# A change to a kernel

A Trainium2 kernel in Tile. Each change is traced through the code before it is run; then its result is given, and at the end why.

## The inputs

From the reference program:

~~~python
D_MODEL = 1024
BATCH = 1
SEQ = 512
DEPTH = 1
MLA_HEADS = 8
MLA_Q_LORA = 256
MLA_KV_LORA = 128
MLA_NOPE = 64
MLA_ROPE = 32
MLA_V = 64
MLA_QK = MLA_NOPE + MLA_ROPE
MLA_WIDTH = MLA_HEADS * MLA_V
ROPE_THETA = 10000.0
FOX_HEADS = 8
FOX_HEAD_DIM = 64
FOX_WIDTH = FOX_HEADS * FOX_HEAD_DIM
Q_BLOCK = 128
IN_SPLIT_SIZES = (MLA_Q_LORA, MLA_KV_LORA, MLA_ROPE, FOX_WIDTH, FOX_WIDTH, FOX_WIDTH, FOX_HEADS, D_MODEL, D_MODEL)
IN_COLS = MLA_Q_LORA + MLA_KV_LORA + MLA_ROPE + 3 * FOX_WIDTH + FOX_HEADS + 2 * D_MODEL
N_EXPERTS = 64
N_GROUPS = 8
TOPK_GROUPS = 4
TOP_K = 6
D_EXPERT = 256
D_SHARED = 256
ROUTED_SCALE = 2.5
EXPERT_BLOCK = 128
N_MOD = 6
NORM_EPS = 1e-6
NEG_INF = -1e30
HEAD_DIM = 64
H_NSA = 4
H_DIL = 6
H_SB = 6
DIL_PAIRS = ((128, 1), (512, 4), (2048, 16))
N_DIL_GROUPS = len(DIL_PAIRS)
H_PER_DIL = H_DIL // N_DIL_GROUPS
CMP_LEN = 32
CMP_STRIDE = 16
CMP_HIDDEN = 128
SEL_BLOCK = 64
SEL_TOPK = 16
WIN_NSA = 512
D_FF = 4 * D_MODEL
RMS_EPS = 1e-6
def setup_inputs(seed=0):
    out = dict(first_inputs(seed))
    for name, value in second_inputs(seed + 1).items():
        if name != "x":
            out[name + "_2"] = value
    return out
def setup_inputs(seed=0):
    import zlib
    import numpy as np
    out = dict(_drawn_inputs(seed))
    spreads = {}
    factors = {'g_mix_norm': 3.141,
     'g_q_lat': 8.0,
     'g_kv_lat': 6.682,
     'norm_mix_2': 4.624,
     'norm_mlp_2': 3.387,
     'qk_gain_nsa_2': 8.0,
     'qk_gain_dil_2': 8.0,
     'cmp_pe_2': 2.871}
    for name, (base, spread) in spreads.items():
        noise = np.random.default_rng([zlib.crc32(name.encode()), seed]).standard_normal(out[name].shape)
        drawn = base * np.exp(spread * noise) if base else spread * noise
        out[name] = jnp.asarray(drawn.astype(out[name].dtype))
    for name, factor in factors.items():
        out[name] = (out[name] * factor).astype(out[name].dtype)
    return out
~~~

## The kernel

This version passes the check below. Parts that the changes do not touch are left out, as marked.

~~~python
import math
from contextlib import ExitStack
import numpy as np
import concourse.bass as bass
import concourse.tile as tile
from concourse import mybir
from concourse.bass import ds
from concourse._compat import with_exitstack
F32 = mybir.dt.float32
F32R = mybir.dt.float32r
BF = mybir.dt.bfloat16
I32 = mybir.dt.int32
# ... lines 13 to 16 left out
T, D, NCH = 512, 1024, 4
KC = D // 128
NEG = -1e30
EPS = 1e-6
def const_table():
# ... lines 22 to 27 left out
    pos = np.arange(T, dtype=np.float32)
# ... lines 29 to 38 left out
    for g, (w, r) in enumerate(((128, 1), (512, 4), (2048, 16))):
# ... lines 40 to 43 left out
class Split:
    def __init__(self, hi, lo):
        self.hi, self.lo = hi, lo
class Kern:
    def __init__(self, ctx, tc, I, out):
        self.ctx, self.tc, self.nc, self.I, self.out = ctx, tc, tc.nc, I, out
        self.keep = ctx.enter_context(tc.tile_pool(name="keep", bufs=1))
        self.wp = ctx.enter_context(tc.tile_pool(name="wp", bufs=1))
        self.ps = ctx.enter_context(tc.tile_pool(name="ps", bufs=1, space=bass.MemoryType.PSUM))
    RAW, HALF = 2048, 1024
    NHI, NLO = 3, 3
    def raw(self, n):
        return self.rp.tile([128, self.RAW], F32, name="raw", bufs=self.nraw)[:, :n]
    def hilo(self, n):
        hi = self.wp.tile([128, self.HALF], F32R, name="whi", bufs=self.NHI)[:, :n]
        lo = self.wp.tile([128, self.HALF], F32R, name="wlo", bufs=self.NLO)[:, :n]
        return hi, lo
    def acc(self, name="acc"):
        return self.ps.tile([128, 512], F32, name=name, tag="acc", bufs=4)
    def sps(self, name="s"):
        return self.ps.tile([128, 512], F32, name=name, tag="s", bufs=2)
    def tps(self, name="t"):
        return self.ps.tile([128, 512], F32, name=name, tag="t", bufs=2)
    def split(self, src, hi, lo):
        self.nc.scalar.activation(hi, src, AF.Copy)
        self.nc.vector.tensor_tensor(lo, src, hi.bitcast(F32), op=OP.subtract)
# ... lines 70 to 72 left out
    def load_w(self, w, c0, n, k0=0, nk=KC):
        r = self.raw(nk * n).rearrange("p (k n) -> p k n", n=n)
        self.nc.sync.dma_start(r, w.rearrange("(k p) n -> p k n", p=128)[:, k0:k0 + nk, c0:c0 + n])
        return r
    def split_w(self, r):
        _, nk, n = r.shape
        hi, lo = self.hilo(nk * n)
        hi = hi.rearrange("p (k n) -> p k n", n=n)
        lo = lo.rearrange("p (k n) -> p k n", n=n)
        self.split(r, hi, lo)
        return Split(hi, lo)
# ... lines 84 to 88 left out
    def stream(self, w, c0, n, nk=KC, k0=0):
        r = self.load_w(w, c0, n, k0, nk)
        h = min(nk, self.HALF // n)
        parts = [self.split_w(r[:, j:j + h]) for j in range(0, nk, h)]
        class B:
            def hi(_, k, s):
                return parts[k // h].hi[:, k % h, s]
            def lo(_, k, s):
                return parts[k // h].lo[:, k % h, s]
        return B()
    def proj(self, out, wb, s, act, nk=KC, k0=0, nk_total=None):
# ... lines 100 to 105 left out
    def consts(self):
        nc, keep, I = self.nc, self.keep, self.I
        self.cst = keep.tile([128, 8], F32, name="cst")
        nc.sync.dma_start(self.cst, I["cst"][:, :8])
        with self.tc.tile_pool(name="cs", bufs=1) as tp:
# ... lines 111 to 118 left out
            self.before = keep.tile([128, 128], BF, name="before")
# ... lines 120 to 129 left out
        at = 0
# ... lines 131 to 143 left out
    def mod_first(self, pool, between):
        nc, I = self.nc, self.I
        condb = pool.tile([128, KC, 32], F32, name="condb", tag="w2k", bufs=4)
        nc.vector.tensor_copy(condb, self.cond[:, :, None].to_broadcast([128, KC, 32]))
# ... lines 148 to 153 left out
        for k in range(KC):
            if k == KC - 2:
                between()
            r = self.load_w(I["w_mod"][0], 0, 2048, k, 1)
            for g in range(4):
                self.mod_last = nc.tensor.matmul(p[32 * g:32 * g + 32], condb[:, k, :], r[:, 0, g * 512:(g + 1) * 512],
                                 start=False, stop=(k == KC - 1))
# ... lines 161 to 168 left out
    def mod_steps(self, j, acc):
        nc, I = self.nc, self.I
        w = I["w_mod"][0]
        def step(q):
            if q == 0:
                nc.gpsimd.memset(acc, 0.0)
                nc.sync.dma_start(acc[0:1, :], I["b_mod"][:, j * D:(j + 1) * D])
            r = self.load_w(w, j * D, D, 2 * q, 2)
# ... lines 177 to 196 left out
    def rstd(self, srcs, st, scr, width=D, after=None):
        nc, n = self.nc, len(srcs)
        for j, src in enumerate(srcs):
# ... lines 200 to 222 left out
    def causal_pair(self, wk, qs, ks, vs, o):
        nc = self.nc
        PTs = []
        for hs in range(2):
            PT = wk.tile([128, 4, 512], F32, name="PT", tag="PT", bufs=2)
            PTs.append(PT)
            for i in range(NCH):
                n = (i + 1) * 128
                s = self.sps()
                nc.tensor.matmul(s[:, :n], qs[hs][:, i * 128:n], ks[hs][:, :n], start=True, stop=False)
# ... lines 233 to 237 left out
        for kb in range(NCH):
            for hs in range(2):
                nc.tensor.matmul(po[hs * 64:(hs + 1) * 64, kb * 128:], vs[hs](kb), PTs[hs][:, kb, kb * 128:],
                                 start=(kb == 0), stop=(kb == NCH - 1))
        self.split(po, o.hi, o.lo)
# ... lines 243 to 245 left out
    def rope_tables(self, pool):
# ... lines 247 to 257 left out
        for name, off in (("cos", 0.25), ("sin", 0.0)):
# ... lines 259 to 270 left out
            outs.append(r)
# ... lines 272 to 274 left out
    def phase_a(self, ffn):
        nc, tc, I = self.nc, self.tc, self.I
        self.modd = tc.dram_tile([4, D], F32, name="modd")
        right = ExitStack()
        self.rp, self.nraw = right.enter_context(tc.tile_pool(name="ar", bufs=1, side="right")), 3
        hp = right.enter_context(tc.tile_pool(name="ah", bufs=1, side="right"))
        hT = Split(hp.tile([128, KC, T], F32R, name="hh", tag="hh"), hp.tile([128, KC, T], F32R, name="hl", tag="hl"))
# ... lines 282 to 289 left out
        for i in range(NCH):
            xi = unit("x").rearrange("p a n -> p (a n)")
            nc.sync.dma_start(xi, I["x"][0, i * 128:(i + 1) * 128, :])
            xs.append(xi)
# ... lines 294 to 299 left out
        def lat_load(h):
# ... lines 301 to 303 left out
            lraw.append(r)
# ... lines 305 to 316 left out
        scc = ap.tile([128, KC], F32, name="scc")
        nc.vector.scalar_tensor_tensor(scc, mc[:, 8:16], 1.0, self.cols[:, g0:g0 + KC], op0=OP.add, op1=OP.mult)
        for k in range(KC):
# ... lines 320 to 328 left out
            self.split(f, hT.hi[:, k, :], hT.lo[:, k, :])
        ql = ap.tile([128, 4, T], F32R, name="ql", tag="o0")
        kl = ap.tile([128, 4, T], F32R, name="kl", tag="o1")
        qlat = Split(ql[:, 0:2], ql[:, 2:4])
        kvlat = Split(kl[:, 0:1], kl[:, 1:2])
        ps = [self.acc() for _ in range(NCH)]
        for kk in range(KC):
            wb, k = lat_w(kk // 2), kk % 2
            for c in range(NCH):
                cc = slice(c * 128, (c + 1) * 128)
                self.mm3(ps[c][:, :NL], hT.hi[:, kk, cc], hT.lo[:, kk, cc], wb.hi[:, k], wb.lo[:, k],
                         kk == 0, kk == KC - 1)
# ... lines 341 to 360 left out
        for j, (o, jo, gn, gj) in enumerate(((qlat, 0, "g_q_lat", 0), (qlat, 1, "g_q_lat", 1), (kvlat, 0, "g_kv_lat", 0))):
# ... lines 362 to 366 left out
            self.split(f, o.hi[:, jo, :], o.lo[:, jo, :])
# ... lines 368 to 373 left out
        sel = ap.tile([64, 96], F32, name="sel")
        nc.vector.memset(sel, 0.0)
        nc.vector.tensor_copy(sel[0:32, 64:96], self.ident[0:32, 0:32])
        nc.vector.tensor_scalar(sel[32:64, 80:96], self.ident[32:64, 32:48], -1.0, None, op0=OP.mult)
        nc.vector.tensor_scalar(sel[32:64, 64:80], self.ident[32:64, 48:64], -1.0, None, op0=OP.mult)
        pk = self.tps()
        nc.tensor.matmul(pk[:96], sel, t12, start=True, stop=True)
# ... lines 381 to 407 left out
        def fox_qk(g, parts=(0, 1)):
            for tl, base, F, row in [((fqt, 416, Fp, 64), (fkt, 928, Fn, 65))[j] for j in parts]:
                wb = self.stream(w, base + g * 256, 256)
                for j in range(2):
                    t = unit("fx")
                    tl.append(t)
# ... lines 414 to 417 left out
                    self.proj(p, wb, slice(j * 128, (j + 1) * 128), hT)
# ... lines 419 to 424 left out
        for k in range(2):
            hi, lo = self.hilo(768 + 256)
            src = wq[:, k, :]
            self.split(src, hi[:, :768], lo[:, :768])
# ... lines 429 to 431 left out
            self.split(s4[:, :, 80:96], h4[:, :, 0:16], l4[:, :, 0:16])
            self.split(s4[:, :, 64:80], h4[:, :, 16:32], l4[:, :, 16:32])
            wqs.append(Split(hi, lo))
        wkv = self.load_w(I["w_kv_up"][0], 0, 1024, 0, 1)
        hi, lo = self.hilo(1024)
        s3 = wkv[:, 0, :].rearrange("p (h a n) -> p a h n", h=8, a=2)
        for a in range(2):
            s = slice(a * 512, (a + 1) * 512)
            self.split(s3[:, a], hi[:, s].rearrange("p (h n) -> p h n", n=64), lo[:, s].rearrange("p (h n) -> p h n", n=64))
        khv = Split(hi, lo)
        q_t, k_t, v_t = [], [], []
        px = None
        for pr in range(4):
# ... lines 445 to 451 left out
            q_t.append(qt)
            k_t.append(kt)
# ... lines 454 to 476 left out
            if pr % 2:
                v_t.append(unit("vm").rearrange("p a (b n) -> p (a b) n", n=256))
# ... lines 479 to 484 left out
        om = Split(ap.tile([128, 4, T], F32R, name="omh", tag="o0"), ap.tile([128, 4, T], F32R, name="oml", tag="o1"))
        of = Split(ap.tile([128, 4, T], F32R, name="ofh", tag="o2"), ap.tile([128, 4, T], F32R, name="ofl", tag="o3"))
        def heads_of(qt, kt, vt, pr, n, o):
            self.causal_pair(ap, [qt[pr][:n, u, :] for u in range(2)], [kt[pr][:n, u, :] for u in range(2)],
                             [lambda kb, j=pr % 2 * 2 + u: vt[pr // 2][:, kb, j * 64:(j + 1) * 64] for u in range(2)],
                             Split(o.hi[:, pr, :], o.lo[:, pr, :]))
        def mla_pair(pr):
            heads_of(q_t, k_t, v_t, pr, 96, om)
        def fox_v(g):
            wb = self.stream(w, 1440 + g * 256, 256)
            fv = unit("fv").rearrange("p a (b n) -> p (a b) n", n=256)
            fvt.append(fv)
            for c in range(NCH):
                p = self.acc()
                cc = slice(c * 128, (c + 1) * 128)
                for k in range(KC):
                    self.mm3(p[:, :256], hT.hi[:, k, cc], hT.lo[:, k, cc], wb.hi(k, ar), wb.lo(k, ar),
                             k == 0, k == KC - 1)
# ... lines 503 to 506 left out
        def gates(b):
            t = unit("gt")
            gt.append(t)
            wb = self.stream(w, 1960 + b * 256, 256)
            for j in range(2):
                p = self.acc()
                self.proj(p, wb, slice(j * 128, (j + 1) * 128), hT)
                nc.scalar.activation(t[:, j, :], p, AF.Tanh, scale=0.5)
        mods = []
        for j in range(2, 6):
            acc = []
            def first(q, j=j, acc=acc):
                if not acc:
                    acc.extend(self.mod_steps(j, ap.tile([128, D], F32, name="macc")))
                acc[q]()
            mods += [lambda q=q, f=first: f(q) for q in range(4)]
        def mod_some(n):
            for _ in range(n):
                mods.pop(0)()
# ... lines 526 to 555 left out
        mg = Split(hp.tile([128, KC, T], F32R, name="mgh", tag="hh"), hp.tile([128, KC, T], F32R, name="mgl", tag="hl"))
# ... lines 557 to 569 left out
                nc.vector.tensor_tensor(f, f, f2, op=OP.add)
                nc.scalar.activation(mg.hi[:, m, :], f, AF.Copy, scale=0.5)
                nc.vector.scalar_tensor_tensor(mg.lo[:, m, :], f, 0.5, mg.hi[:, m, :].bitcast(F32),
                                               op0=OP.mult, op1=OP.subtract)
        att.close()
        self.open_mid()
        if ffn:
            self.open_head()
        xr = self.xres
        with tc.tile_pool(name="wo", bufs=1, side="right") as wo:
            mgate = wo.tile([128, D], F32, name="mgate")
            for half in range(2):
                ps = [self.acc() for _ in range(4)]
                for kk in range(KC):
                    if kk % 2 == 0:
                        r = self.load_w(I["w_out"][0], 0, D, kk, 2)
                    if half == 0 and kk == 4:
                        self.rowcast(mgate, self.modd[0:1, :])
                        for i in range(NCH):
                            nc.sync.dma_start(xr[:, i, :], I["x"][0, i * 128:(i + 1) * 128, :])
                        self.ffn_mod(wo)
                    wb = self.split_w(r[:, kk % 2:kk % 2 + 1])
                    for c in range(2):
                        cc = slice((2 * half + c) * 128, (2 * half + c + 1) * 128)
                        for n in range(2):
                            s = slice(n * 512, (n + 1) * 512)
                            self.mm3(ps[2 * c + n], mg.hi[:, kk, cc], mg.lo[:, kk, cc], wb.hi[:, 0, s], wb.lo[:, 0, s],
                                     kk == 0, kk == KC - 1)
                for c in range(2):
                    for n in range(2):
                        s = slice(n * 512, (n + 1) * 512)
                        f = wo.tile([128, 512], F32, name="of", bufs=2)
                        nc.vector.tensor_tensor(f, ps[2 * c + n], mgate[:, s], op=OP.mult)
                        x = xr[:, 2 * half + c, s]
                        nc.vector.tensor_tensor(x, x, f, op=OP.add)
                if ffn:
                    self.ffn_norm(half)
        right.close()
    def open_mid(self):
        self.mid = self.ctx.enter_context(self.tc.tile_pool(name="mid", bufs=1))
        self.xres = self.mid.tile([128, NCH, D], F32, name="xres")
        self.mods = ExitStack()
        mp = self.mods.enter_context(self.tc.tile_pool(name="mods", bufs=1))
        self.gff = mp.tile([128, D], F32, name="gff")
    def ffn_mod(self, pool):
        g = pool.tile([128, D], F32, name="gfn")
        self.rowcast(g, self.I["g_ffn_norm"])
        self.rowcast(self.af, self.modd[2:3, :])
# ... lines 618 to 629 stand in the diff
        self.hd = ExitStack()
        hp = self.hp = self.hd.enter_context(self.tc.tile_pool(name="bh", bufs=1))
        self.shf = hp.tile([128, D], F32, name="shf")
        self.af = hp.tile([128, D], F32, name="af")
        self.h2T = Split(hp.tile([128, KC, T], F32R, name="h2h"), hp.tile([128, KC, T], F32R, name="h2l"))
        self.h2d = self.tc.dram_tile([T, D], F32, name="h2d")
    def ffn_norm(self, half):
        nc, hp, hT = self.nc, self.hp, self.h2T
        xr = [self.xres[:, 2 * half + c, :] for c in range(2)]
        st = hp.tile([128, 6], F32, name="st2", bufs=2)
        scr = hp.tile([128, D], F32, name="scr2", tag="scr", bufs=1)
        rs = self.rstd(xr, st, lambda j: scr)
        for c in range(2):
            i = 2 * half + c
            h2 = hp.tile([128, D], F32, name="h2", tag="h2", bufs=2)
            nc.vector.scalar_tensor_tensor(h2, xr[c], rs[c], self.af, op0=OP.mult, op1=OP.mult)
            nc.vector.tensor_tensor(h2, h2, self.shf, op=OP.add)
            nc.sync.dma_start(self.h2d[i * 128:(i + 1) * 128, :], h2)
            for h in range(2):
                t = self.tps()
                for k in range(4):
                    kk = 4 * h + k
# ... lines 652 to 672 stand in the diff
        nb = len(blocks)
        pi = self.sps("pi")
        for j, ex in enumerate(blocks):
            oh = pool.tile([128, NCH, 128], BF, name="oh", tag="oh", bufs=2)
            for a, b, col, pay in ex:
                for c in range(NCH):
                    nc.vector.tensor_scalar(oh[:, c, a:b], self.iota1[:, :b - a], col[:, c:c + 1], None, op0=OP.is_equal)
                for c in range(NCH):
                    nc.tensor.matmul(pi[a:b, j * 6:j * 6 + 6], oh[:, c, a:b], pay(c), start=(c == 0), stop=(c == NCH - 1))
        t = pool.tile([128, 8, 6], F32, name="sli", tag="sli", bufs=2)[:, :nb]
        nc.vector.tensor_copy(t, pi[:, :nb * 6].rearrange("p (b f) -> p b f", f=6))
        a = pool.tile([128, 8, 2], F32, name="slj", tag="slj", bufs=2)[:, :nb]
        toki, tokf, gate = out
        nc.vector.scalar_tensor_tensor(a[:, :, 0], t[:, :, 1], 128.0, t[:, :, 0], op0=OP.mult, op1=OP.add)
        nc.vector.tensor_scalar(a[:, :, 1], t[:, :, 2], -1.0, 1.0, op0=OP.mult, op1=OP.add)
        nc.vector.scalar_tensor_tensor(tokf, a[:, :, 1], self.oob, a[:, :, 0], op0=OP.mult, op1=OP.add)
        nc.vector.tensor_copy(toki, tokf)
        nc.vector.tensor_tensor(gate, t[:, :, 3], t[:, :, 4], op=OP.add)
        nc.vector.tensor_tensor(gate, gate, t[:, :, 5], op=OP.add)
    def gather(self, xg, tok):
        return self.nc.gpsimd.indirect_dma_start(
            out=xg, out_offset=None, in_=self.h2d, in_offset=bass.IndirectOffsetOnAxis(ap=tok, axis=0),
            bounds_check=T - 1, oob_is_err=False)
# ... lines 696 to 702 stand in the diff
                nc.tensor.transpose(t[:, k * 128:(k + 1) * 128], xg[:, (4 * h + k) * 128:(4 * h + k + 1) * 128], self.ident)
            t4 = t.rearrange("p (k n) -> p k n", k=4)
            s = slice(4 * h, 4 * h + 4)
            if split:
                self.split(t4, hi[:, s], lo[:, s])
            elif h:
                nc.vector.tensor_copy(hi[:, s], t4)
            else:
                nc.scalar.activation(hi[:, s], t4, AF.Copy)
        return Split(hi, lo)
    def expert_h(self, parts, xT, gate):
        nc, ep = self.nc, self.ep
        pg = self.acc()
        for kk in range(KC):
            h, k = kk // 4, kk % 4
            if xT.lo is None:
                for a, b, ws in parts:
                    nc.tensor.matmul(pg[a:b], xT.hi[:, kk, a:b], ws[h][:, k, :], start=(kk == 0), stop=(kk == KC - 1))
                continue
            if k % 2 == 0:
                w = self.split_w(parts[0][2][h][:, k:k + 2])
            self.mm3(pg, xT.hi[:, kk], xT.lo[:, kk], w.hi[:, k % 2, :], w.lo[:, k % 2, :], kk == 0, kk == KC - 1)
        hs = ep.tile([128, 256], F32, name="hs", bufs=2)
        self.act_last = nc.scalar.activation(hs, pg[:, :256], AF.Silu)
        nc.vector.scalar_tensor_tensor(hs, hs, gate, pg[:, 256:], op0=OP.mult, op1=OP.mult)
        return hs
    def expert_out(self, parts, hs):
        nc, ep = self.nc, self.ep
        t = self.sps("ht")
        for j in range(2):
# ... lines 733 to 751 stand in the diff
        nc, xr = self.nc, self.xres
        for c in range(NCH):
            for h in range(2):
                p = self.acc()
                s = slice(h * 512, (h + 1) * 512)
                for i, (S, y) in enumerate(done):
                    l = S[:, c * 128:(c + 1) * 128]
                    nc.tensor.matmul(p, l, y.hi[:, s], start=(i == 0), stop=False)
                    nc.tensor.matmul(p, l, y.lo[:, s], start=False, stop=(i == len(done) - 1))
                nc.vector.tensor_tensor(xr[:, c, s], xr[:, c, s], p, op=OP.add)
    def phase_b(self):
        nc, tc, I = self.nc, self.tc, self.I
        xr, hT, hp = self.xres, self.h2T, self.hp
        E, STAT, LONE, NB = self.E, self.STAT, self.LONE, self.NB
        bwx = ExitStack()
        self.rp, self.nraw = bwx.enter_context(tc.tile_pool(name="bw", bufs=1, side="right")), self.NX
# ... lines 768 to 774 stand in the diff
        nc.scalar.activation(lg, pl[:64], AF.Copy)
        pt = self.tps()
        for c in range(NCH):
            nc.tensor.transpose(pt[:, c * 64:(c + 1) * 64], lg[:, c * 128:(c + 1) * 128], self.ident[:64, :64])
        sco = hp.tile([128, NCH, E], F32, name="sco")
        nc.scalar.activation(sco, pt[:, :256].rearrange("p (c e) -> p c e", c=NCH), AF.Sigmoid)
        br = hp.tile([128, E], F32, name="br")
        self.rowcast(br, I["b_router"])
        cho = hp.tile([128, NCH, E], F32, name="cho")
        nc.vector.tensor_tensor(cho, sco, br[:, None, :].to_broadcast([128, NCH, E]), op=OP.add)
        it = hp.tile([128, T], I32, name="it")
        nc.gpsimd.iota(it, pattern=[[1, T]], base=0, channel_multiplier=0)
        self.iotaT = rt.tile([128, T], F32, name="iotaT")
        nc.gpsimd.tensor_copy(self.iotaT, it)
        i128 = self.iotaT[:, 0:128]
        i64 = i128[:, 0:64]
        self.iota1 = rt.tile([128, 128], BF, name="iota1")
        nc.vector.tensor_scalar(self.iota1, i128, 1.0, None, op0=OP.add)
        ip = hp.tile([128, 1], I32, name="ip")
        nc.gpsimd.iota(ip, pattern=[[0, 1]], base=0, channel_multiplier=1)
        ipf = hp.tile([128, 1], F32, name="ipf")
        nc.vector.tensor_copy(ipf, ip)
        self.oob = rt.tile([128, 1], F32, name="oob")
        nc.vector.tensor_scalar(self.oob, ipf, 4096.0, None, op0=OP.add)
        xgs = []
        for j in range(3):
            t = rt.tile([128, D], F32, name=f"xg{j}")
            nc.gpsimd.memset(t, 0.0)
            xgs.append(t)
        g8 = hp.tile([128, NCH, 8, 8], F32, name="g8", tag="scr", bufs=1)
        for c in range(NCH):
            for g in range(8):
                nc.vector.max(out=g8[:, c, g, :], in_=cho[:, c, g * 8:(g + 1) * 8])
        gs = hp.tile([128, NCH, 8], F32, name="gs")
        nc.vector.tensor_tensor(gs, g8[:, :, :, 0], g8[:, :, :, 1], op=OP.add)
        gm = hp.tile([128, NCH, 8], F32, name="gm")
        gi = hp.tile([128, NCH, 8], U32, name="gi")
        gif = hp.tile([128, NCH, 8], F32, name="gif")
        for c in range(NCH):
            nc.vector.max(out=gm[:, c, :], in_=gs[:, c, :])
            nc.vector.max_index(out=gi[:, c, :], in_max=gm[:, c, :], in_values=gs[:, c, :])
        nc.vector.tensor_copy(gif, gi)
        gk = hp.tile([128, NCH, 8], F32, name="gk")
        g1 = hp.tile([128, NCH, 8], F32, name="g1")
        i8 = i64[:, None, 0:8].to_broadcast([128, NCH, 8])
        for j in range(4):
            o = gk if j == 0 else g1
            nc.vector.tensor_tensor(o, i8, gif[:, :, j:j + 1].to_broadcast([128, NCH, 8]), op=OP.is_equal)
# ... lines 823 to 863 left out
        def payload(pay, gate, scr):
            shp = list(gate.shape)
# ... lines 866 to 874 left out
        pays = hp.tile([128, NCH, STAT, 6], BF, name="pays")
        scr = hp.tile([128, NCH, 2 * NB], F32, name="pscr")
        payload(pays, sco[:, :, :STAT], scr[:, :, :STAT])
        tok = rt.tile([128, NB], I32, name="tok")
        tokf = rt.tile([128, NB], F32, name="tokf")
        gate = rt.tile([128, NB], F32, name="gate")
        self.slot_info(hp, [[(0, 128, pos[:, :, e], lambda c, e=e: pays[:, c, e, :])] for e in range(STAT)],
                       (tok[:, :STAT], tokf[:, :STAT], gate[:, :STAT]))
        for j in range(2):
            self.gather(xgs[j], tok[:, j:j + 1])
# ... lines 885 to 888 left out
        nc.vector.tensor_scalar(key[:, :STAT], i64[:, :STAT], -1.0, -100.0, op0=OP.mult, op1=OP.add)
        dg = hp.tile([64, 2, E], F32, name="dg")
        cc_ = hp.tile([64, 4], F32, name="ccol")
        for j, src in enumerate((key, cnr)):
# ... lines 893 to 896 left out
        nc.vector.tensor_scalar(cc_[:, 3:4], cc_[:, 2:3], -1.0, float(LONE + E - STAT - 1), op0=OP.mult, op1=OP.add)
        nc.vector.tensor_scalar(cc_[:, 2:3], cc_[:, 2:3], float(STAT), None, op0=OP.add)
        P = hp.tile([64, 2, NB], F32, name="P")
        nc.vector.tensor_scalar(P[:, 0], i128[:64, :NB], cc_[:, 2:3], None, op0=OP.is_equal)
        nc.vector.tensor_copy(P[:, 0, :STAT], self.ident[:64, :STAT])
        nc.vector.tensor_scalar(P[:, 1], i128[:64, :NB], cc_[:, 3:4], None, op0=OP.is_equal)
        nc.vector.memset(P[:, 1, :LONE], 0.0)
# ... lines 904 to 908 left out
        for j in range(2):
            nc.tensor.matmul(pk[:, j * 2 * NB:(j + 1) * 2 * NB], ce[:, j], P2, start=True, stop=True)
        ids = rt.tile([1, 2 * NB], I32, name="ids")
        nc.vector.tensor_copy(ids, pk[0:1, 2 * NB:4 * NB])
        lim = hp.tile([128, 2, NB], F32, name="lim")
        nc.gpsimd.memset(lim, 64.0)
        nc.gpsimd.memset(lim[:, 0, :LONE], 128.0)
        nc.gpsimd.memset(lim[:, 0, LONE:LONE + self.WIDE], 96.0)
        nc.gpsimd.memset(lim[:, 1, LONE:LONE + self.WIDE], 32.0)
        lim2 = lim.rearrange("p h b -> p (h b)")
        over = hp.tile([1, 2 * NB], F32, name="over")
        nc.vector.tensor_tensor(over, pk[0:1, :2 * NB], lim2[0:1], op=OP.subtract)
        cnt = rt.tile([1, 2 * NB + 1], I32, name="cnt")
        nc.vector.tensor_copy(cnt[:, :2 * NB], over)
        nc.vector.tensor_reduce(cnt[:, 2 * NB:], over, axis=AX.X, op=OP.max)
        perm = []
        for name, src in (("pos", pos), ("gate", sco)):
            t = self.tps()
            for c in range(NCH):
                nc.tensor.transpose(t[:64, c * 128:(c + 1) * 128], src[:, c, :], self.ident)
            sT = hp.tile([64, 512], F32, name="sT", tag="h2", bufs=2)
            nc.scalar.activation(sT, t[:64], AF.Copy)
            t = self.tps()
            for c in range(NCH):
                nc.tensor.matmul(t[:, c * 2 * NB:(c + 1) * 2 * NB], sT[:, c * 128:(c + 1) * 128], P2, start=True, stop=True)
            o = (rt if name == "pos" else hp).tile([128, NCH, 2 * NB], F32, name="perm_" + name)
            nc.scalar.activation(o, t[:, :NCH * 2 * NB].rearrange("p (c b) -> p c b", c=NCH), AF.Copy)
            perm.append(o)
        slot, pgate = perm
        past = rt.tile([128, NCH, 2 * NB], F32, name="past")
        nc.vector.tensor_tensor(past, slot, lim2[:, None, :].to_broadcast([128, NCH, 2 * NB]), op=OP.subtract)
        pay = rt.tile([128, NCH, 2 * NB, 6], BF, name="pay")
        payload(pay, pgate, scr)
        hs = Split(hp.tile([128, 2, T], F32R, name="shh"), hp.tile([128, 2, T], F32R, name="shl"))
        sgs = []
        wgs = [self.split_w(wg[:, j:j + 4]) for j in (0, 4)]
        for j in range(2):
            p = self.acc()
            s = slice(j * 128, (j + 1) * 128)
            for k in range(KC):
                self.mm3(p, wgs[k // 4].hi[:, k % 4, s], wgs[k // 4].lo[:, k % 4, s], hT.hi[:, k, :], hT.lo[:, k, :],
                         k == 0, k == KC - 1)
            sg = hp.tile([128, 512], F32, name="sg", tag="h2", bufs=2)
            nc.scalar.activation(sg, p, AF.Silu)
            sgs.append(sg)
        wu = self.stream(I["w_sh_up"][0], 0, 256)
        for j in range(2):
            p = self.acc()
            self.proj(p, wu, slice(j * 128, (j + 1) * 128), hT)
            nc.vector.tensor_tensor(sgs[j], sgs[j], p, op=OP.mult)
            self.split(sgs[j], hs.hi[:, j, :], hs.lo[:, j, :])
        ar = slice(0, None)
        for n in range(2):
            wd = self.stream(I["w_sh_down"][0], n * 512, 512, nk=2)
            s = slice(n * 512, (n + 1) * 512)
            for c in range(NCH):
                p = self.acc()
                cc = slice(c * 128, (c + 1) * 128)
                for k in range(2):
                    self.mm3(p, hs.hi[:, k, cc], hs.lo[:, k, cc], wd.hi(k, ar), wd.lo(k, ar), k == 0, k == 1)
# ... lines 969 to 980 stand in the diff
            js = [p] if p < LONE else [p, NB + p]
            es = []
            for j in js:
                ld, (e,) = nc.values_load_multi_w_load_instructions(
# ... lines 985 to 991 stand in the diff
        def info(b0, b1):
            self.slot_info(ep, [[(a, b, slot[:, :, j], lambda c, j=j: pay[:, c, j, :]) for a, b, j in experts(p)]
                                for p in range(b0, b1)], (tok[:, b0:b1], tokf[:, b0:b1], gate[:, b0:b1]))
        def tiles(p):
            ws = loads.pop(p)
            a = self.share(p)
# ... lines 998 to 1026 stand in the diff
            with tc.For_i(0, 2 * NB) as j:
                c4 = ep.tile([128, NCH], F32, name="c4")
                p4 = ep.tile([128, NCH, 6], BF, name="p4")
                nc.vector.tensor_copy(c4, past[:, :, ds(j, 1)].rearrange("p c o -> p (c o)"))
                nc.vector.tensor_copy(p4, pay[:, :, ds(j, 1), :].rearrange("p c o f -> p (c o) f"))
                ne = nc.values_load(cnt[0:1, ds(j, 1)], min_val=-T, max_val=T)
                e = nc.values_load(ids[0:1, ds(j, 1)], min_val=0, max_val=E - 1)
                for b in range(NCH):
                    with tc.If(ne > 128 * b):
                        if b:
                            nc.vector.tensor_scalar(c4, c4, -128.0, None, op0=OP.add)
                        o1 = ep.tile([128, 1], I32, name="o_tok")
                        o2 = ep.tile([128, 1], F32, name="o_tokf")
# ... lines 1040 to 1047 stand in the diff
    def tail(self, then=None):
        nc, tc, I, xr = self.nc, self.tc, self.I, self.xres
        with tc.tile_pool(name="cb", bufs=1, side="right") as cp:
            gfin = cp.tile([128, D], F32, name="gfin")
            self.rowcast(gfin, I["g_final"].rearrange("(o d) -> o d", o=1))
            for i in range(NCH):
                x = xr[:, i, :]
                scr = cp.tile([128, D], F32, name="scr3", bufs=2)
                st = cp.tile([128, 3], F32, name="st3", bufs=2)
                rs = self.rstd([x], st, lambda j: scr)[0]
                nc.vector.scalar_tensor_tensor(x, x, rs, gfin, op0=OP.mult, op1=OP.mult)
                if then:
                    then(i)
    def norm_chunk(self, pool, i, gname, hT, after=None):
        nc = self.nc
        g0 = self.col0[gname]
        x = self.xres[:, i, :]
        xn = pool.tile([128, D], F32, name="xn", tag="xn", bufs=2)
        st = pool.tile([128, 3], F32, name="nst", bufs=2)
        rs = self.rstd([x], st, lambda j: xn, after=after)[0]
        nc.vector.tensor_scalar(xn, x, rs, None, op0=OP.mult)
        for h in range(2):
            t = self.tps()
            for k in range(4):
                kk = 4 * h + k
                nc.tensor.transpose(t[:, k * 128:(k + 1) * 128], xn[:, kk * 128:(kk + 1) * 128], self.ident)
            f = pool.tile([128, 4, 128], F32, name="nf", tag="nf", bufs=2)
            nc.vector.tensor_tensor(f, t.rearrange("p (k n) -> p k n", k=4),
                                    self.cols[:, g0 + 4 * h:g0 + 4 * h + 4, None].to_broadcast([128, 4, 128]),
                                    op=OP.mult)
            sl = (slice(None), slice(4 * h, 4 * h + 4), slice(i * 128, (i + 1) * 128))
            self.split(f, hT.hi[sl], hT.lo[sl])
    def qk_norm(self, pool, p, gcol, dst):
        nc = self.nc
        n = p.shape[-1]
        sq = pool.tile([128, 512], F32, name="qsq", tag="w2k", bufs=3)[:, :n]
        nc.scalar.activation(sq, p, AF.Square)
        tot = self.tps()
        nc.tensor.matmul(tot[:, :n], self.bd, sq, start=True, stop=True)
        r = pool.tile([128, 512], F32, name="qr", tag="w2k", bufs=3)[:, :n]
        nc.scalar.activation(r, tot[:, :n], AF.Ln, bias=self.eps, scale=1.0 / 64)
        nc.scalar.activation(r, r, AF.Exp, scale=-0.5)
        t = pool.tile([128, 512], F32, name="qt", tag="w2k", bufs=3)[:, :n]
        nc.vector.tensor_tensor(t, r, r, op=OP.mult)
        nc.scalar.activation(sq, tot[:, :n], AF.Identity, bias=self.eps, scale=1.0 / 64)
        nc.vector.scalar_tensor_tensor(t, sq, -0.5, t, op0=OP.mult, op1=OP.mult)
        nc.vector.scalar_tensor_tensor(r, t, 1.5, r, op0=OP.add, op1=OP.mult)
        for u in range(2):
# ... lines 1096 to 1099 left out
    def open_c(self):
# ... lines 1101 to 1103 left out
        self.chp = self.crx.enter_context(tc.tile_pool(name="chp", bufs=1, side="right"))
        hp = self.chp
        self.cT = Split(hp.tile([128, KC, T], F32R, name="c_hh", tag="hh"), hp.tile([128, KC, T], F32R, name="c_hl", tag="hl"))
# ... lines 1107 to 1112 left out
    def phase_c(self):
        nc, tc, I = self.nc, self.tc, self.I
        ar = slice(0, None)
        xr, hp, hT = self.xres, self.chp, self.cT
        self.cn.close()
        cat = hp.tile([128, 6, T], F32, name="cat")
# ... lines 1119 to 1141 left out
        for j in range(3):
# ... lines 1143 to 1146 left out
            mk.append(m)
# ... lines 1148 to 1159 left out
        def nsa_q():
            qa = []
            wb = self.stream(w, 0, 256)
            for j in range(2):
# ... lines 1164 to 1166 left out
                self.proj(p, wb, slice(j * 128, (j + 1) * 128), hT)
                self.qk_norm(ap, p, [gq[:, 0:1]] * 2, [t[0:64, u, :] for u in range(2)])
                qa.append(t)
            return qa
        def nsa_kv():
# ... lines 1172 to 1178 left out
            for q in range(4):
                wb = self.split_w(raws[q // 2][:, 2 * (q % 2):2 * (q % 2) + 2])
                for k in range(2):
                    kk = 2 * q + k
                    for c in range(NCH):
                        cc = slice(c * 128, (c + 1) * 128)
                        self.mm3(ps[c][:, :N], hT.hi[:, kk, cc], hT.lo[:, kk, cc], wb.hi[:, k], wb.lo[:, k],
                                 kk == 0, kk == KC - 1)
# ... lines 1187 to 1203 left out
        def nsa_cmp(kvc):
            w1 = []
            for c in range(2):
                t = ap.tile([128, 16, 128], F32, name="w1", tag="PT", bufs=2)
                nc.sync.dma_start(t, I["cmp_w1_2"][0, c].rearrange("(a p) h -> p a h", p=128))
                w1.append(t)
# ... lines 1210 to 1223 left out
            for c in range(2):
                raw = raws[c]
                for l in range(2):
                    rows = slice(l * 64, (l + 1) * 64)
                    for half in range(2):
                        a0 = 8 * half
                        src = t[c * 64:(c + 1) * 64, 16 * half:16 * half + 496].rearrange("p (n a l) -> p a n l", a=8, l=2)
                        nc.vector.tensor_tensor(raw[rows, a0:a0 + 8, :], src[:, :, :, l],
# ... lines 1232 to 1260 left out
        def block_proj(c0, b, fin):
            wb = self.stream(w, c0 + 256 * b, 256)
            for j in range(2):
                p = self.acc()
                self.proj(p, wb, slice(j * 128, (j + 1) * 128), hT)
# ... lines 1266 to 1280 left out
        def v_proj(c0, name):
            vt = ap.tile([128, 4, 384], F32, name=name)
            ps = [self.acc() for _ in range(NCH)]
            for h in range(2):
                wb = self.stream(w, c0, 384, nk=4, k0=4 * h)
                for k in range(4):
                    kk = 4 * h + k
                    for c in range(NCH):
                        cc = slice(c * 128, (c + 1) * 128)
                        self.mm3(ps[c][:, :384], hT.hi[:, kk, cc], hT.lo[:, kk, cc], wb.hi(k, ar), wb.lo(k, ar),
                                 kk == 0, kk == KC - 1)
# ... lines 1292 to 1294 left out
        def nsa_pair(pr, qt, ks, kvt, gt, kc, vc):
# ... lines 1296 to 1329 left out
            for src in range(2):
                PTs = []
                for u in range(2):
# ... lines 1333 to 1342 left out
                    PTs.append(PT)
# ... lines 1344 to 1348 left out
        def dil_all(vt):
            po = self.acc("po")
            for u in range(2):
                rows = slice(u * 64, (u + 1) * 64)
                for i in range(NCH):
# ... lines 1354 to 1356 left out
                    for gr in range(3):
# ... lines 1358 to 1367 left out
                        Ps.append((P, k0, m))
# ... lines 1369 to 1390 left out
        def sb_pair(pr, vt):
# ... lines 1392 to 1414 left out
            for u in range(2):
                for kb, t, n in ((1, B[u], 512), (2, C[u], 256), (0, A[u], 512)):
# ... lines 1417 to 1423 left out
                    h = Split(pc[:, 0, c2], pc[:, 1, c2]) if kb == 2 else Split(pt[u][:, 2 * kb], pt[u][:, 2 * kb + 1])
                    self.split(e, h.hi, h.lo)
# ... lines 1426 to 1437 left out
            def tri(t, h):
                for j, x in enumerate((h.hi, h.lo)):
# ... lines 1440 to 1482 left out
        def out_half(pool, name, act, nkk, half, fin, k0=0):
            ps = [self.acc() for _ in range(4)]
            for kk in range(nkk):
                if kk % 2 == 0:
                    r = self.load_w(I[name][0], 0, D, k0 + kk, 2)
# ... lines 1488 to 1500 left out
        mT = Split(hp.tile([128, KC, T], F32R, name="m_hh", tag="hh"), hp.tile([128, KC, T], F32R, name="m_hl", tag="hl"))
        nr = ExitStack()
        np_ = nr.enter_context(tc.tile_pool(name="mn", bufs=1, side="right"))
        co = Split(np_.tile([128, 6, T], F32R, name="cath"), np_.tile([128, 6, T], F32R, name="catl"))
        for k in range(6):
            self.split(cat[:, k, :], co.hi[:, k, :], co.lo[:, k, :])
# ... lines 1507 to 1511 left out
        for half in range(2):
            u = Split(up.tile([128, 16, T], F32R, name="uh", bufs=1), up.tile([128, 16, T], F32R, name="ul", bufs=1))
            for b in range(8):
                wb = self.stream(I["w_up_2"][0], half * 2048 + b * 256, 256)
                for j in range(2):
# ... lines 1517 to 1521 left out
                    self.split(f, u.hi[:, 2 * b + j, :], u.lo[:, 2 * b + j, :])
# ... lines 1523 to 1543 left out
def block_kernel(ctx, tc, I, out, phases="A"):
# ... lines 1545 to 1548 left out
    else:
# ... lines 1550 to 1552 left out
        if "B" in phases:
            with tc.tile_pool(name="xx", bufs=1, side="right") as xp:
                K.rp, K.nraw = xp, 2
                K.modd = tc.dram_tile([4, D], F32, name="modd")
                for j in range(2, 6):
                    for f in K.mod_steps(j, xp.tile([128, D], F32, name="macc")):
# ... lines 1559 to 1577 left out
_INS = ['x', 'c', 'positions', 'w_mod', 'b_mod', 'g_mix_norm', 'w_in', 'b_forget', 'g_q_lat', 'w_q_up', 'g_kv_lat',
        'w_kv_up', 'w_o_mla', 'w_o_fox', 'w_out', 'g_ffn_norm', 'w_router', 'b_router', 'w_exp_gate', 'w_exp_up',
        'w_exp_down', 'w_sh_gate', 'w_sh_up', 'w_sh_down', 'g_final', 'norm_mix_2', 'norm_mlp_2', 'w_in_2',
        'qk_gain_nsa_2', 'qk_gain_dil_2', 'cmp_pe_2', 'cmp_w1_2', 'cmp_w2_2', 'w_out_2', 'w_up_2', 'w_down_2']
def kernel(**inputs):
# ... lines 1583 to 1586 left out
    arrays, I = {}, {}
    for name in _INS + ['cst']:
        a = _np.ascontiguousarray(inputs[name]) if name != 'cst' else const_table()
        arrays[f"in_{name}_dram"] = a
        I[name] = nc.dram_tensor(f"in_{name}_dram", a.shape, mybir.dt.from_np(a.dtype), kind="ExternalInput").ap()
    out = nc.dram_tensor("out_0_dram", (1, T, D), F32, kind="ExternalOutput").ap()
# ... lines 1593 to 1596 left out
~~~

## The check

Each version is built for the chip and then run in the instruction-level simulator with its race detector on. The run must end, and the outputs must be finite and agree with the reference within bounds. A version can fail by a data race, a semaphore race, a deadlock, NaN or inf, wrong values, a read of memory that it has not written, or a refusal by the build. The simulator fills memory that was never written with NaN and refuses most reads of bytes that still belong to an earlier tile. Tile gives a tile its slot at its first write; tiles of one tag take their slots in the order in which the code first writes them, while other ready work may be reordered; a deadlock over slots is found when the kernel is built. The race detector takes semaphore waits and drains, with what follows from them, as order. Queue order serves between TensorE's matmuls and transposes, except in the row-tile case below; on another engine it does not order a compute instruction's write after an earlier compute instruction's read, whatever the distance. It also counts as data races, when nothing orders them, two engines on one PSUM bank and 32-partition quadrant, reads included; two matmuls from different row tiles of one tiling mode into one bank and quadrant; and two Pool instructions in which different Q7 cores both read or both write the same 16 partitions, the cores being counted from each operand's start partition. A wait on an engine's compute instruction covers its earlier compute instructions. Most reads of SBUF or PSUM bytes last written under another tensor's name are refused, padding included.

## Change 1, to the kernel above

~~~diff
--- before.py
+++ after.py
@@ -618,12 +618,12 @@
         self.rowcast(self.shf, self.modd[1:2, :])
         self.rowcast(self.gff, self.modd[3:4, :])
         self.nc.vector.scalar_tensor_tensor(self.af, self.af, 1.0, g, op0=OP.add, op1=OP.mult)
-    NX, NY = 8, 3
+    NX, NY = 8, 4
     E = 64
     STAT, ALONE, WIDE = 3, 5, 14
     LONE = STAT + ALONE
     NB = LONE + (E - LONE) // 2
-    BATCH = 2
+    BATCH = 1
     def share(self, p):
         return 128 if p < self.LONE else 96 if p < self.LONE + self.WIDE else 64
     def open_head(self):
@@ -652,21 +652,21 @@
                     nc.tensor.transpose(t[:, k * 128:(k + 1) * 128], h2[:, kk * 128:(kk + 1) * 128], self.ident)
                 sl = (slice(None), slice(4 * h, 4 * h + 4), slice(i * 128, (i + 1) * 128))
                 self.split(t.rearrange("p (k n) -> p k n", k=4), hT.hi[sl], hT.lo[sl])
-    def expert_loads(self, es, down=None, dyn=False):
+    def expert_loads(self, es, gu, down, sel):
         nc, I = self.nc, self.I
-        sel = (lambda a, e: a[ds(e, 1)].rearrange("o k n -> (o k) n")) if dyn else (lambda a, e: a[e])
         ws = [[] for _ in es]
         for h in range(2):
             for e, w in zip(es, ws):
-                r = self.raw(2048).rearrange("p (k n) -> p k n", k=4)
+                r = gu(h).rearrange("p (k n) -> p k n", k=4)
                 for u, name in enumerate(("w_exp_gate", "w_exp_up")):
                     src = sel(I[name][0], e).rearrange("(k p) n -> p k n", p=128)[:, 4 * h:4 * h + 4, :]
                     nc.sync.dma_start(r[:, :, u * 256:(u + 1) * 256], src)
                 w.append(r)
         for e, w in zip(es, ws):
-            r = (down or self.raw)(2048).rearrange("p (k n) -> p k n", k=2)
-            self.last_load = nc.sync.dma_start(r, sel(I["w_exp_down"][0], e).rearrange("(k p) n -> p k n", p=128))
-            w.append(r)
+            for k in range(2):
+                r = down(k)
+                self.last_load = nc.sync.dma_start(r, sel(I["w_exp_down"][0], e)[k * 128:(k + 1) * 128, :])
+                w.append(r)
         return ws
     def slot_info(self, pool, blocks, out):
         nc = self.nc
@@ -696,7 +696,7 @@
     def slots_T(self, xg, split):
         nc, ep = self.nc, self.ep
         hi = ep.tile([128, KC, 128], F32R if split else F32, name="xth", bufs=2)
-        lo = ep.tile([128, KC, 128], F32R, name="xtl", bufs=2) if split else None
+        lo = ep.tile([128, KC, 128], F32R, name="xtl", bufs=1) if split else None
         for h in range(2):
             t = self.tps()
             for k in range(4):
@@ -733,19 +733,19 @@
             nc.tensor.transpose(t[:, j * 128:(j + 1) * 128], hs[:, j * 128:(j + 1) * 128], self.ident)
         hT = ep.tile([128, 2, 128], F32, name="hT", bufs=2)
         nc.vector.tensor_copy(hT, t[:, :256].rearrange("p (j n) -> p j n", j=2))
-        y = Split(ep.tile([128, D], F32R, name="yh", bufs=self.BATCH), ep.tile([128, D], F32R, name="yl", bufs=self.BATCH))
+        y = Split(ep.tile([128, D], F32R, name="yh", bufs=2), ep.tile([128, D], F32R, name="yl", bufs=2))
         for h in range(2):
             p = self.acc()
             s = slice(h * 512, (h + 1) * 512)
             for j in range(2):
                 for a, b, ws in parts:
-                    nc.tensor.matmul(p[a:b], hT[:, j, a:b], ws[2][:, j, s], start=(j == 0), stop=(j == 1))
-            yg = ep.tile([128, 512], F32, name="yg", bufs=2)
+                    nc.tensor.matmul(p[a:b], hT[:, j, a:b], ws[2 + j][:, s], start=(j == 0), stop=(j == 1))
+            yg = ep.tile([128, 512], F32, name="yg", bufs=1)
             nc.vector.tensor_tensor(yg, p, self.gff[:, s], op=OP.mult)
             self.split(yg, y.hi[:, s], y.lo[:, s])
         return y
     def pick(self, tokf):
-        S = self.ep.tile([128, T], F32R, name="S", bufs=self.BATCH + 1)
+        S = self.ep.tile([128, T], F32R, name="S", bufs=2)
         self.nc.vector.tensor_scalar(S, self.iotaT, tokf, None, op0=OP.is_equal)
         return S
     def combine(self, done):
@@ -768,7 +768,12 @@
         rt = bwx.enter_context(tc.tile_pool(name="rt", bufs=1, side="right"))
         wr = self.stream(I["w_router"][0], 0, 64)
         wg = self.load_w(I["w_sh_gate"][0], 0, 256)
-        loads = {e: self.expert_loads([e]) for e in range(2)}
+        def load_static(e):
+            wd = self.raw(2048)
+            loads[e] = self.expert_loads([e], lambda h: self.raw(2048), lambda k: wd[:, k * D:(k + 1) * D], lambda a, e: a[e])
+        loads = {}
+        for e in range(2):
+            load_static(e)
         pl = self.acc()
         self.proj(pl[:64], wr, slice(0, 64), hT)
         lg = hp.tile([64, 512], F32, name="lg", tag="h2", bufs=2)
@@ -969,12 +974,21 @@
                 f = hp.tile([128, 512], F32, name="shf", tag="scr", bufs=1)
                 nc.vector.tensor_tensor(f, p, self.gff[:, s], op=OP.mult)
                 nc.vector.tensor_tensor(xr[:, c, s], xr[:, c, s], f, op=OP.add)
-        loads[2] = self.expert_loads([2])
+        load_static(2)
         self.hd.close()
         ex = ExitStack()
         self.ep = ep = ex.enter_context(tc.tile_pool(name="be", bufs=1))
-        def down(n):
-            return ep.tile([128, self.RAW], F32, name="rawd", bufs=self.NY)[:, :n]
+        turn = 0
+        def gu(h):
+            nonlocal turn
+            turn += 1
+            if turn % 3:
+                return self.raw(2048)
+            return ep.tile([128, self.RAW], F32, name="rawl", bufs=self.NY)
+        def down(k):
+            return self.wp.tile([128, self.HALF], F32R, name=("whi", "wlo")[k], bufs=(self.NHI, self.NLO)[k]).bitcast(F32)
+        def dyn(a, e):
+            return a[ds(e, 1)].rearrange("o k n -> (o k) n")
         def load(p):
             if p < STAT or p >= NB:
                 return
@@ -985,7 +999,7 @@
                     ids[0:1, j:j + 1], engines=[mybir.EngineType.SP], min_val=0, max_val=E - 1)
                 self.order(self.last_load, ld[0])
                 es.append(e)
-            loads[p] = self.expert_loads(es, down, dyn=True)
+            loads[p] = self.expert_loads(es, gu, down, dyn)
         def experts(p):
             a = self.share(p)
             return [(0, a, p)] + ([(a, 128, NB + p)] if a < 128 else [])
@@ -998,29 +1012,37 @@
             if a == 128:
                 return [(0, 128, ws[0])]
             return [(0, 64, ws[0])] + ([(64, 96, ws[0])] if a == 96 else []) + [(a, 128, ws[1])]
-        info(STAT, STAT + 4)
-        known, done, prev = STAT + 4, [], None
-        for p in range(STAT, STAT + 2):
-            load(p)
-        for p in range(NB):
-            if p:
-                load(p + STAT - 1)
-            if p + 2 < NB:
-                self.gather(xgs[(p + 2) % 3], tok[:, p + 2:p + 3])
+        pairs, seq = list(range(LONE, NB)), list(range(STAT))
+        for i, p in enumerate(pairs):
+            seq.append(p)
+            if i % 5 == 2 and STAT + i // 5 < LONE:
+                seq.append(STAT + i // 5)
+        assert sorted(seq) == list(range(NB))
+        info(STAT, LONE)
+        info(LONE, LONE + 4)
+        known, done = LONE + 4, []
+        xT = self.slots_T(xgs[0], True)
+        for i, p in enumerate(seq):
+            if i == STAT - 1:
+                for q in seq[STAT:STAT + 2]:
+                    load(q)
+            if i >= STAT and i + 2 < NB:
+                load(seq[i + 2])
+            if i + 2 < NB:
+                q = seq[i + 2]
+                self.gather(xgs[(i + 2) % 3], tok[:, q:q + 1])
             if p + 4 >= known and known < NB:
                 nxt = min(known + 6, NB)
                 info(known, nxt)
                 known = nxt
-            xT = self.slots_T(xgs[p % 3], p < LONE)
             parts = tiles(p)
             hs = self.expert_h(parts, xT, gate[:, p:p + 1])
+            if i + 1 < NB:
+                xT = self.slots_T(xgs[(i + 1) % 3], i + 1 < STAT)
             if len(done) == self.BATCH:
                 self.combine(done)
                 done = []
-            if prev:
-                done.append((self.pick(tokf[:, p - 1:p]), self.expert_out(*prev)))
-            prev = parts, hs
-        done.append((self.pick(tokf[:, NB - 1:]), self.expert_out(*prev)))
+            done.append((self.pick(tokf[:, p:p + 1]), self.expert_out(parts, hs)))
         self.combine(done)
         mx = nc.values_load(cnt[0:1, 2 * NB:], min_val=-T, max_val=T)
         with tc.If(mx > 0):
@@ -1040,8 +1062,8 @@
                         o3 = ep.tile([128, 1], F32, name="o_gate")
                         self.slot_info(ep, [[(0, 128, c4, lambda c: p4[:, c, :])]], (o1, o2, o3))
                         self.gather(xgs[0], o1)
-                        xT = self.slots_T(xgs[0], True)
-                        parts = [(0, 128, self.expert_loads([e], down, dyn=True)[0])]
+                        xT = self.slots_T(xgs[0], False)
+                        parts = [(0, 128, self.expert_loads([e], gu, down, dyn)[0])]
                         self.combine([(self.pick(o2), self.expert_out(parts, self.expert_h(parts, xT, o3)))])
         ex.close()
         bwx.close()
~~~

### Trace

1. Hunks in order.
 - `NX, NY = 8, 4`; `BATCH = 1`.
 - `expert_loads` takes `gu`, `down` and `sel`. The down weights arrive as two [128,1024] halves.
 - `xtl` drops to 1 buf; `yh`/`yl` stay at 2; `yg` drops to 1; `S` goes from 3 to 2.
 - `load_static` puts the down weights into one `raw` tile.
 - `gu` rotates raw, raw, `rawl`. Dynamic `down(k)` uses `whi`/`wlo` of `wp`.
 - The loop follows `seq`, transposes one expert ahead and calls `expert_out` in the same trip.
 - The fallback transposes without the split.

2. Space. Per partition, the new `rawl` with 4 bufs of 2048 fp32 takes 32768 bytes, against 24576 for `rawd`: +8192. Savings are `xtl` 8·128·4 = 4096, `yg` 512·4 = 2048 and `S` 512·4 = 2048, in total 8192. The `be` pool changes by 0 bytes, and `wp` gains no slots because the same tags and bufs are named. No growth.

3. Shapes and operands. The dynamic source `sel(...)[k * 128:(k + 1) * 128, :]` is [128,1024], the destination `down(k)` is [128,1024] viewed as F32, and both sides are F32, so there is no cast. The consumer `ws[2 + j][:, s]` reads [128,512] of half j, where `ws` is [h0, h1, d0, d1]. The contraction row j·128+p matches `hT[:, j]`, which holds columns j·128 onward. For static experts, `wd[:, k*D:(k+1)*D]` gives the same two halves. The index arithmetic holds.

4. `seq` by hand. LONE = 8, NB = 8 + 28 = 36. `seq` begins 0,1,2,8,9,10,3,11,12,13,14,15,4,16. The insertions come at i = 2, 7, 12, 17, 22 for experts 3 to 7. At i = 27, STAT+5 = 8 is not below LONE, so nothing is added. All 36 appear and the assert holds.

5. Is `tok` written before each gather? `info(3,8)` and `info(8,12)` run first, and columns 0 to 2 come from the static `slot_info`.
 - Trip i=3 (p=8) gathers `seq[5]` = 10 < 12, then `p + 4 >= known` writes 12..17.
 - Trip i=6 (p=3) gathers 12, already written.
 - Trip i=10 (p=14) gathers 4, then writes 18..23.
 - p=20 writes 24..29 and p=26 writes 30..35.

 A gathered pair is at most two or three pairs ahead, so it stays below `known`. Every column is written first.

6. `xgs` rotation. Trip i gathers into slot (i+2)%3 and transposes slot (i+1)%3. At i=0, slot 2 is filled and slot 1 read. At i=1, slot 0 is refilled after its pre-loop transpose; Tile tracks that write after read. Out-of-range rows keep the memset or older finite data. No unwritten read appears here.

7. Is the split branch still used inside the loop? Pre-loop `slots_T(xgs[0], True)` serves expert 0, and `i + 1 < STAT` is true at i=0 and i=1, which serves experts 1 and 2. Expert 2, processed at i=2, therefore has `xT.lo` set. Its `expert_h` calls `split_w(parts[0][2][h][:, k:k + 2])` at kk = 0, 2, 4, 6. Each call is `hilo(2*512)`, one `whi` and one `wlo`. Four new tiles of each tag are needed during expert 2.

8. What else uses those tags at i=2? The order inside the trip is `if i == STAT - 1: for q in seq[STAT:STAT + 2]: load(q)`, before `tiles(p)` and `expert_h`. Here q is 8, then 9. `js = [p] if p < LONE else [p, NB + p]` gives two experts each, since 8 and 9 are not below 8. Each expert calls `down(0)` and `down(1)`. So the `whi` writes in code order are 8a, 8b, 9a, 9b, followed by the four of expert 2's `split_w`. The printed constant is `NHI, NLO = 3, 3`.

9. Who frees a slot for 9b? The three slots hold 8a, 8b and 9a. Earlier `split_w` tiles of experts 0 and 1 can be released by then, but that still leaves only three in all. 8a and 8b are last read by `expert_out` of pair 8 (trip i=3), and 9a by that of pair 9 (i=4). So 9b cannot be written until `expert_out` for pair 8 is done. Expert 2's `whi` tiles follow 9b in their tag, so they wait for the same event.

10. Can pair 8 run ahead of expert 2, which would break the wait? Pair 8's gate/up product goes into `pg = self.acc()`, tag `acc`, 4 bufs. In code order, expert 2's `pg` is written before pair 8's. Expert 2's `pg` is first written by `mm3` on `w.hi`, which is a `whi` tile behind 9b. The chain is: 9b needs the release of 8a; that needs `expert_out(8)`; that needs `hs` of pair 8, from its `pg`; that needs expert 2's `pg` first; that needs expert 2's split; that needs 9b. The loop closes, and the same holds for `wlo`. Reordering of ready work cannot help, because both links are orders within a tag.

11. Are `raw` slots a separate block? Static 2 holds three (two gate/up and `wd`). `turn` gives load(8) raw, raw, rawl, raw and load(9) raw, rawl, raw, raw. That is 3+3+3 = 9 against NX = 8, so load(9)'s last raw tile waits for a release. Expert 2's gate/up tiles would give one, but only after its `expert_h`, which step 10 blocks. This adds a second wait that depends on the same stuck work.

12. Remaining places. One `xtl` buf: the transpose for expert 1 waits for `expert_h(0)`, which is earlier in code, so there is no cycle. `S` with 2 and `yh` with 2 under `BATCH = 1`: `combine` runs before the next `pick`, so these are fine. One `yg` only serialises the halves. In the fallback, `split` False with an F32 `hi` feeds plain fp32 matmuls.

13. Weighing. Data paths, indices and space come out consistent. The slot cycle on `whi`/`wlo` at i=2 is certain from the printed counts, four down tiles ahead of expert 2's splits in three slots. It is met when the kernel is built, before any value is computed. The left-out lines are not seen to change `NHI` or `NLO`. The forecast is a deadlock found by the build.

Verdict before the run: it deadlocks (chance of passing: 4 in 100).

### Result

The version deadlocked.

~~~text
DeadlockException: Deadlock detected!
Tile oh_4802 (needed by I-4803, InstTensorScalarPtr from kernel.py::679) is waiting for a slot of tag 'oh' (without tag= or offset=, a tile's tag is its name) of pool 'be' (bufs=2); all of that tag's slots are held by oh_4768, oh_4785.
Tile xth_4907 (needed by I-4913, InstActivation from kernel.py::711) is waiting for a slot of tag 'xth' (without tag= or offset=, a tile's tag is its name) of pool 'be' (bufs=2); all of that tag's slots are held by xth_4458, xth_4656.
Tile S_4952 (needed by I-4953, InstTensorScalarPtr from kernel.py::749) is waiting for a slot of tag 'S' (without tag= or offset=, a tile's tag is its name) of pool 'be' (bufs=2); all of that tag's slots are held by S_4506, S_4701.
Tile t_5035 (needed by I-5036, InstMatmult from kernel.py::703) is waiting for a slot of tag 't' (without tag= or offset=, a tile's tag is its name) of pool 'ps' (bufs=2); all of that tag's slots are held by t_4908, t_4914.
Tile raw_4598 (needed by I-4599, InstDMACopy from kernel.py::663) is waiting for a slot of tag 'raw' (without tag= or offset=, a tile's tag is its name) of pool 'bw' (bufs=8); all of that tag's slots are held by raw_4163, raw_4164, raw_4167, raw_4549, raw_4552, raw_4558, raw_4589, raw_4595.
If the tiles on a line above must be live at the same time, raise bufs= for their tag or give some of them another tag.
  line 1615, in kernel: with tile.TileContext(nc) as tc:
~~~

## Trying a fix

Steps 10 and 11 found it. raw_4598 is load(9)'s last `raw`; static 2 holds raw_4163, raw_4164 and raw_4167. Expert 2's `whi`/`wlo` splits stand behind load(9)'s down tiles, so xth_4458 stays held. The splits must precede both loads; the two loads alone therefore move.

~~~diff
--- before.py
+++ after.py
@@ -1024,7 +1024,4 @@
         xT = self.slots_T(xgs[0], True)
         for i, p in enumerate(seq):
-            if i == STAT - 1:
-                for q in seq[STAT:STAT + 2]:
-                    load(q)
             if i >= STAT and i + 2 < NB:
                 load(seq[i + 2])
@@ -1038,4 +1035,7 @@
             parts = tiles(p)
             hs = self.expert_h(parts, xT, gate[:, p:p + 1])
+            if i == STAT - 1:
+                for q in seq[STAT:STAT + 2]:
+                    load(q)
             if i + 1 < NB:
                 xT = self.slots_T(xgs[(i + 1) % 3], i + 1 < STAT)
~~~

Expert 2's splits now come first in `whi` and `wlo`, and its gate/up tiles free the ninth `raw`. Load(9)'s second down tile waits only for `expert_out` of pair 8, which needs no later load. No later loop trip splits weights. Three pairs need exactly 8 `raw` and 4 `rawl`. Space is unchanged. The remaining risk is a fault after scheduling that the deadlock hid, in left-out code or in the new use of `wp`. Chance of passing: 80 in 100.

The patched version passed the check.

The patched version passed the check; it was not run on a chip. The patch cures the cycle and keeps the new down tags. It gives up the early code position of loads 8 and 9. "The splits must precede both loads" is false: only pair 9's down tiles have to follow the splits. By count, gate/up loads, or all of load(8), could stay ahead.

## Why change 1 failed

Within a tag, tiles are first written in the order in which the code writes them, so a tile that nearer work needs can stand behind a prefetched one. That rule comes from the stated check. A shortage of slots alone is only a wait; it becomes permanent when the release needs, directly or through waits on other tags, a tile further back in the same order. In the kernel before the change, `down` took its own `rawd` tag, so expert 2's `whi`/`wlo` splits never queued behind down tiles.

On a chip. The build stops while the instructions are being ordered, so no program exists and nothing reaches a chip.

The trace in hindsight. The forecast was right. Steps 7 to 11 decided it. The message names the `raw` wait that step 11 ranked second; the `whi` order of steps 8 to 10 is what makes it permanent. That 9b waits with 9a holding a slot is not shown by the message: likely 9a was never written. The patched version still asks for nine `raw`, but expert 2's splits no longer queue behind down tiles, so static 2's gate/up tiles can be released. Apart from the body of `mm3`, no deciding step rested on left-out lines.

To carry over. When prefetched tiles move into a tag that nearer work still uses, list that tag's first writes in code order and count its slots; then see whether the release of any tile ahead needs work that writes the same tag later.
